# A change to a kernel

A Trainium2 kernel in raw Bass for eight cores. Each change is traced through the code before it is run; then its result is given, and at the end why.

## The inputs

From the reference program:

~~~python
D_MODEL = 2048
BATCH = 4
SEQ = 4096
DEPTH = 1
POOL_WIDTH = D_MODEL // 2
POOL_WINDOWS = (2, 4, 8, 16)
N_POOL_GROUPS = len(POOL_WINDOWS)
POOL_GROUP = POOL_WIDTH // N_POOL_GROUPS
CONV_WIDTH = D_MODEL // 2
CONV_KERNEL = 31
D_FF = ((8 * D_MODEL // 3 + 255) // 256) * 256
N_BRANCHES = 2
IN_WIDTH = POOL_WIDTH + 2 * CONV_WIDTH + N_BRANCHES * D_MODEL
FFN_RESIDUAL_WEIGHT = 0.5
EPS = 1e-6
kernel_name = "gated_pool_conformer_macaron_block"
def setup_inputs(seed: int = 0) -> dict:
    key = jax.random.key(seed)
    ks = jax.random.split(key, 24)
    f32 = jnp.float32
    def nrm(k, shape, fan_in, scale=1.0):
        return (jax.random.normal(k, shape, f32) * (scale * fan_in ** -0.5)).astype(f32)
    def gain(k, shape):
        return (1.0 + 0.02 * jax.random.normal(k, shape, f32)).astype(f32)
    L = DEPTH
    return {
        "x": jax.random.normal(ks[0], (BATCH, SEQ, D_MODEL), f32),
        "ffn1_norm": gain(ks[1], (L, D_MODEL)),
        "ffn1_w_in": nrm(ks[2], (L, D_MODEL, 2 * D_FF), D_MODEL),
        "ffn1_w_out": nrm(ks[3], (L, D_FF, D_MODEL), D_FF),
        "mix_norm": gain(ks[4], (L, D_MODEL)),
        "w_in": nrm(ks[5], (L, D_MODEL, IN_WIDTH), D_MODEL),
        "b_in": (0.02 * jax.random.normal(ks[6], (L, IN_WIDTH), f32)).astype(f32),
        "pool_w_grp": nrm(ks[7], (L, N_POOL_GROUPS, POOL_GROUP, POOL_GROUP), POOL_GROUP),
        "pool_scale": gain(ks[8], (L, POOL_WIDTH)),
        "pool_w_proj": nrm(ks[9], (L, POOL_WIDTH, D_MODEL), POOL_WIDTH),
        "conv_dw": nrm(ks[10], (L, CONV_KERNEL, CONV_WIDTH), CONV_KERNEL),
        "conv_b": (0.02 * jax.random.normal(ks[11], (L, CONV_WIDTH), f32)).astype(f32),
        "conv_ln_g": gain(ks[12], (L, CONV_WIDTH)),
        "conv_ln_b": (0.02 * jax.random.normal(ks[13], (L, CONV_WIDTH), f32)).astype(f32),
        "conv_w_proj": nrm(ks[14], (L, CONV_WIDTH, D_MODEL), CONV_WIDTH),
        "w_out": nrm(ks[15], (L, D_MODEL, D_MODEL), D_MODEL),
        "ffn2_norm": gain(ks[16], (L, D_MODEL)),
        "ffn2_w_in": nrm(ks[17], (L, D_MODEL, 2 * D_FF), D_MODEL),
        "ffn2_w_out": nrm(ks[18], (L, D_FF, D_MODEL), D_FF),
        "final_norm": gain(ks[19], (D_MODEL,)),
    }
~~~

## The kernel

This version passes the check below. Parts that the changes do not touch are left out, as marked.

~~~python
from contextlib import ExitStack
import numpy as np
import concourse.bass as bass
import concourse.mybir as mybir
from concourse.bass_utils import run_bass_kernel_spmd
F32 = mybir.dt.float32
BF16 = mybir.dt.bfloat16
AF = mybir.ActivationFunctionType
ALU = mybir.AluOpType
D = 2048
DFF = 5632
NKD = D // 128
NKF = DFF // 128
SEQ = 4096
BATCH = 4
TOK_CORE = 2048
T = 1024
HALO = 32
WCOL = T + HALO
NT = TOK_CORE // T
POOLW = 1024
CONVW = 1024
KCONV = 31
INW = POOLW + 2 * CONVW + 2 * D
EPS = 1e-6
RING = 4
NBANK = 8
PE, ACT, DVE, POOL, SP = "tensor", "scalar", "vector", "gpsimd", "sync"
ENGS = (PE, ACT, DVE, POOL, SP)
# ... lines 30 to 32 left out
C_NF = C_N3 + NKD
C_BIN = C_NF + NKD
C_PSC = C_BIN + INW // 128
C_CVB = C_PSC + 8
C_LNG = C_CVB + 8
C_LNB = C_LNG + 8
C_CVK = C_LNB + 8
C_MASK = C_CVK + 8 * KCONV
C_EPS = C_MASK + 1
C_INVC = C_EPS + 1
NCST = C_INVC + 4 * HALO
class Buf:
    __slots__ = ("name", "w", "r")
    def __init__(self, name):
        self.name = name
        self.w = None
        self.r = []
class Prog:
    def __init__(self, nc, stack, dry=False):
        self.nc = nc
        self.stack = stack
        self.dry = dry
        self.q = {e: [] for e in ENGS}
        self.sems = {}
        self.cnt = {}
        self.seen = {e: {} for e in ENGS}
        for e in ENGS:
            self.newsem(e)
        self.n_ops = 0
    def newsem(self, key):
        if not self.dry:
            self.sems[key] = self.stack.enter_context(self.nc.semaphore("s_" + str(key)))
        self.cnt[key] = 0
        return key
    def _deps(self, eng, reads, writes):
        need = {}
        def add(tok, raw):
            if tok is None:
                return
            key, val, teng = tok
            if teng == eng and key == eng and eng == PE:
                return
            if need.get(key, 0) < val:
                need[key] = val
# ... lines 77 to 83 left out
        for key, val in need.items():
# ... lines 85 to 87 left out
        return out
    def op(self, eng, fn, reads=(), writes=(), semkey=None, incval=1):
        if self.dry:
            return None
        waits = self._deps(eng, reads, writes)
        key = semkey if semkey is not None else eng
        self.cnt[key] += incval
        tok = (key, self.cnt[key], eng)
        sems = self.sems
        sem = sems[key]
        def emit(e, waits=waits, fn=fn, sem=sem, incval=incval):
            for k, v in waits:
                e.wait_ge(sems[k], v)
            fn(e).then_inc(sem, incval)
        self.q[eng].append(emit)
        self.n_ops += 1
        for b in writes:
            b.w = tok
            b.r = []
        for b in reads:
            b.r.append(tok)
        return tok
    def wait_for(self, eng, bufs):
        if self.dry:
            return
        waits = self._deps(eng, bufs, ())
        sems = self.sems
        def emit(e, waits=waits):
            for k, v in waits:
                e.wait_ge(sems[k], v)
        self.q[eng].append(emit)
    def emit_all(self):
        with self.nc.Block() as block:
            for ename in ENGS:
                lst = self.q[ename]
                if not lst:
                    continue
                def body(e, lst=lst):
                    for f in lst:
                        f(e)
                getattr(block, ename)(body)
THIRDS = [(0, 352), (352, 704), (704, 1056)]
HALVES = [(32, 544), (544, 1056)]
PG = 528
NPG = NKF
class WStream:
    def __init__(self, P, ring):
        self.P = P
        self.ring = ring
        self.n = 0
        self.bufs = [Buf(f"ring{i}") for i in range(RING)]
        self.semk = [P.newsem(f"ring{i}") for i in range(RING)]
        self.early = []
    def get(self, wt, k0, nk, c0, gate=()):
        if self.early:
            return self.early.pop(0)
        s = self.n % RING
        self.n += 1
        src = wt[k0 * 128:(k0 + nk) * 128, c0:c0 + 256].rearrange("(kc p) c -> p kc c", p=128)
        dst = self.ring[s]
        self.P.op(POOL, lambda e, dst=dst, src=src, nk=nk: e.dma_start(out=dst[:, 0:nk, :], in_=src),
                  reads=list(gate), writes=[self.bufs[s]], semkey=self.semk[s], incval=16)
        return s
def emit_program(nc, st, dr):
    P = Prog(nc, st)
    def sb(name, shape, dt):
        return st.enter_context(nc.sbuf_tensor(name, shape, dt))
    H = sb("H", [128, NKD, WCOL], BF16)
    BIG = sb("BIG", [128, NPG * PG], F32)
    SG = sb("SG", [128, 8 * PG], F32)
    CST = sb("CST", [128, NCST], F32)
    ONES = sb("ONES", [128, 128], F32)
    NTMP = 4
    TMP = [sb(f"TMP{i}", [128, WCOL], F32) for i in range(NTMP)]
    RS = sb("RS", [128, WCOL], F32)
    ACC = sb("ACC", [128, WCOL], F32)
    ACC2 = sb("ACC2", [128, WCOL], F32)
    GH = sb("GH", [128, 8, HALO], F32)
    UH = sb("UH", [128, 8, 16], F32)
    ring = [sb(f"ring{i}", [128, 16, 256], BF16) for i in range(RING)]
    banks = [st.enter_context(nc.psum_tensor(f"bank{i}", [128, 512], F32)) for i in range(NBANK)]
    W = WStream(P, ring)
    ACTB = BIG[:].bitcast(BF16).rearrange("p (c w) -> p c w", w=WCOL)
    GC = BIG[:, 0:20 * PG].rearrange("p (c w) -> p c w", w=WCOL)
    SGBF = SG[:].bitcast(BF16).rearrange("p (c w) -> p c w", w=WCOL)
    XS = SG[:].rearrange("p (c w) -> p c w", w=WCOL)
    XHV = H[:].rearrange("p c w -> p (c w)").bitcast(F32).rearrange("p (c w) -> p c w", w=WCOL)
    BIGX = BIG[:].rearrange("p (c w) -> p c w", w=WCOL)
# ... lines 176 to 179 left out
    b_CST, b_ONES = Buf("CST"), Buf("ONES")
    SEGB = [0, 352, 368, 512, 544, 704, 880, 1024, 1056]
    b_RSs = [Buf(f"RS{q}") for q in range(len(SEGB) - 1)]
    b_ACCs = [Buf(f"ACCs{q}") for q in range(len(SEGB) - 1)]
    b_ACC2, b_GH, b_UH = Buf("ACC2"), Buf("GH"), Buf("UH")
    b_ACC = b_ACCs
    b_bank = [Buf(f"bank{i}") for i in range(NBANK)]
    def seg(bufs, lo, hi):
        return [b for q, b in enumerate(bufs) if SEGB[q] < hi and SEGB[q + 1] > lo]
    def rsb(lo, hi):
        return seg(b_RSs, lo, hi)
    def gcb(s):
        return [pg[2 * s], pg[2 * s + 1]]
    def xsb(s):
        return [sgp[2 * s], sgp[2 * s + 1]]
    def merged(j):
        return ACTB[:, 20 + j, :]
    def pld(j):
        return ACTB[:, 36 + j, :]
    def sgb(j):
        return SGBF[:, j, :] if j < 8 else ACTB[:, 28 + j, :]
    def sgb_b(j):
        return [sgp[j]] if j < 8 else [pg[28 + j]]
    def uslot(s):
        return BIG[:, (20 + 4 * s) * PG:(24 + 4 * s) * PG].rearrange("p (c w) -> p c w", w=WCOL)
    def uslot_b(s):
        return pg[20 + 4 * s:24 + 4 * s]
    def ptile(s):
        return BIG[:, (28 + 4 * s) * PG:(32 + 4 * s) * PG].rearrange("p (c w) -> p c w", w=WCOL)
    def ptile_b(s):
        return pg[28 + 4 * s:32 + 4 * s]
    CNPG = [12, 13, 14, 15, 16, 17, 18, 19]
    CSLOT = [8, 9, 0, 1, 2, 3, 4, 5]
    state = {"bank": 0, "tmp": 0, "pe": 0.0, "tm": (0.0, 0.0)}
    held = set()
    def nbank():
        i = state["bank"]
        while i in held:
            i = (i + 1) % NBANK
        state["bank"] = (i + 1) % NBANK
        return i
    def ntmp():
        i = state["tmp"]
        state["tmp"] = (i + 1) % NTMP
        return i
    def cst(c):
        return CST[:, c:c + 1]
    def tl(pieces, i):
        if len(pieces) == 3:
            return pieces[i]
        return (i * 528, i * 528 + 512)
    def tlb(t, pieces, i):
        if len(pieces) == 3:
            return b_T[t][2 * i:2 * i + 2]
        return b_T[t][3 * i:3 * i + 3]
    P.op(SP, lambda e: e.dma_start(out=CST[:], in_=dr["cst"]), writes=[b_CST], semkey=P.newsem("cload"), incval=16)
    P.op(DVE, lambda e: e.memset(ONES[:], 1.0), writes=[b_ONES])
    xT, outT = dr["xT"], dr["outT"]
    dx = {k: [Buf(f"{k}_{j}") for j in range(NKD)] for k in ("x2", "x3", "x4")}
    b_out = [Buf(f"out{j}") for j in range(NKD)]
    sem_slot = {}
    def slot_sem(kind, s):
        if (kind, s) not in sem_slot:
            sem_slot[(kind, s)] = P.newsem(f"{kind}{s}")
        return sem_slot[(kind, s)]
    def load(dst, dst_b, src, src_b, key):
        P.op(SP, lambda e: e.dma_start(out=dst, in_=src), reads=src_b, writes=dst_b, semkey=key, incval=16)
    def rows(t, j):
        return t[j * 128:(j + 1) * 128, :]
    def mm_group(dsts, s, kb, nk, nkc, m, rhs, pieces):
        def mm(e):
            ins = None
            for kc in range(nk):
                k = kb + kc
                for (lo, hi), d in zip(pieces, dsts):
                    ins = e.matmul(banks[d][:, 0:hi - lo], ring[s][:, kc, m * 128:(m + 1) * 128], rhs(k)[:, lo:hi],
                                   start=(k == 0), stop=(k == nkc - 1))
            return ins
        return mm
    def proj(wt, nkc, c0, rhs, rb, pieces, stream=False, order=None, mid=None):
        dst = [[nbank() for _ in pieces] for m in range(2)]
        step = sum(max(hi - lo, 60) / 2400.0 + 0.0022 for lo, hi in pieces)
        for kb in range(0, nkc, 16):
            nk = min(16, nkc - kb)
            s = W.get(wt, kb, nk, c0)
            if stream:
                ks = order if order is not None else list(range(nk))
                for q, kc in enumerate(ks):
                    def mm(e, s=s, kc=kc, q=q):
                        ins = None
                        for m in range(2):
                            for (lo, hi), d in zip(pieces, dst[m]):
                                ins = e.matmul(banks[d][:, 0:hi - lo], ring[s][:, kc, m * 128:(m + 1) * 128],
                                               rhs(kc)[:, lo:hi], start=(q == 0), stop=(q == nkc - 1))
                        return ins
                    P.op(PE, mm, reads=[W.bufs[s]] + rb(kc), writes=[b_bank[d] for m in range(2) for d in dst[m]])
                    if mid is not None and q in mid:
                        mid[q](dst)
                state["pe"] += 2 * nk * step
                state["tm"] = (state["pe"], state["pe"])
            else:
                deps = [b for k in range(kb, kb + nk) for b in rb(k)]
                tm = []
                for m in range(2):
                    P.op(PE, mm_group(dst[m], s, kb, nk, nkc, m, rhs, pieces), reads=[W.bufs[s]] + deps,
                         writes=[b_bank[d] for d in dst[m]])
                    state["pe"] += nk * step
                    tm.append(state["pe"])
                state["tm"] = tuple(tm)
        return dst
    def rhs_H(k):
        return H[:, k, :]
    def hb(k):
        return [b_H[k]]
    class Finish:
        def __init__(self, acc, b_acc, n, dst, b_dst, lo0):
            self.acc, self.b_acc, self.n, self.dst, self.b_dst, self.lo0 = acc, b_acc, n, dst, b_dst, lo0
            self.at = []
        def mm(self, lo, hi, bnk, off):
            P.op(PE, lambda e: e.matmul(banks[bnk][:, off:off + hi - lo], ONES[:], self.acc[:, lo:hi],
                                        start=True, stop=True),
                 reads=self.b_acc + [b_ONES], writes=[b_bank[bnk]])
            self.at.append((lo, hi, bnk, off))
        def main(self):
            if self.lo0 == 0:
                pcs = [(0, 512), (512, 1024)]
            else:
                pcs = HALVES
            for lo, hi in pcs:
                self.mm(lo, hi, nbank(), 0)
        def rest(self, bnk):
            if self.lo0 == 0:
                self.mm(1024, 1056, bnk, 352)
        def root(self, p0, p1):
            cuts = [0, 352, 512, 704, 1024, 1056] if self.lo0 == 0 else [32, 288, 544, 800, 1056]
            for lo, hi in zip(cuts, cuts[1:]) if p0 == self.lo0 else ():
                a, z, bnk, off = next(q for q in self.at if q[0] <= lo and hi <= q[1])
                b_d = seg(self.b_dst, lo, hi)
                P.op(ACT, lambda e, lo=lo, hi=hi, bnk=bnk, o=off + lo - a: e.activation(
                    out=self.dst[:, lo:hi], in_=banks[bnk][:, o:o + hi - lo], func=AF.Sqrt, bias=cst(C_EPS),
                    scale=1.0 / self.n), reads=[b_bank[bnk], b_CST], writes=b_d + ([b_bank[bnk]] if off else []))
            for lo, hi in zip(cuts, cuts[1:]):
                if lo < p0 or hi > p1:
                    continue
                b_d = seg(self.b_dst, lo, hi)
                P.op(DVE, lambda e, lo=lo, hi=hi: e.reciprocal(out=self.dst[:, lo:hi], in_=self.dst[:, lo:hi]),
                     reads=b_d, writes=b_d)
    def stats_rs(acc, b_acc, lo):
        f = Finish(acc, b_acc, D, RS, b_RSs, lo)
        return {11: lambda dst: f.main(), 15: lambda dst: f.rest(dst[0][0])}, f.root
    class Stats:
        def __init__(self, acc, b_acc, lo, cg):
            self.acc, self.b_acc, self.lo, self.cg = acc, b_acc, lo, cg
            self.k = 0
            self.first = None
            self.pend = []
        def flush(self):
            lo = self.lo
            n = WCOL - lo
            for t in self.pend:
                if self.k == 0:
                    self.first = t
                else:
                    if self.k == 1:
                        in0, in0b = TMP[self.first][:, 0:n], b_T[self.first]
                    else:
                        in0, in0b = self.acc[:, lo:WCOL], self.b_acc
                    P.op(DVE, lambda e, t=t, in0=in0: e.tensor_tensor(out=self.acc[:, lo:WCOL], in0=in0,
                                                                     in1=TMP[t][:, 0:n], op=ALU.add),
                         reads=in0b + b_T[t], writes=self.b_acc)
                self.k += 1
            self.pend = []
        def feed(self, j, x, xb, h_dve=False):
            lo = self.lo
            n = WCOL - lo
            t = ntmp()
            P.op(ACT, lambda e: e.activation(out=TMP[t][:, 0:n], in_=x[:, lo:WCOL], func=AF.Square),
                 reads=xb, writes=b_T[t])
            if self.cg is not None:
                cg = self.cg + j
                if h_dve:
                    P.op(DVE, lambda e: e.tensor_scalar(out=H[:, j, lo:WCOL], in0=x[:, lo:WCOL], scalar1=cst(cg),
                                                        scalar2=None, op0=ALU.mult),
                         reads=xb + [b_CST], writes=[b_H[j]])
                else:
                    P.op(ACT, lambda e: e.activation(out=H[:, j, lo:WCOL], in_=x[:, lo:WCOL], func=AF.Copy,
                                                     scale=cst(cg)), reads=xb + [b_CST], writes=[b_H[j]])
            self.pend.append(t)
    def ffn_in(w_in, pieces, stats0, hooks):
        for b in range(NKF // 2):
            dg = proj(w_in, NKD, b * 256, rhs_H, hb, pieces, stream=(b == 0), mid=stats0[0] if b == 0 else None)
            ts = [ntmp(), ntmp()]
            if b == 0:
                work = [(m, i) for i in range(len(pieces)) for m in range(2)]
            else:
                work = [(m, i) for m in range(2) for i in range(len(pieces))]
            for m, i in work:
                lo, hi = pieces[i]
                if b == 0 and m == 0:
                    stats0[1](lo, hi)
                a, z = tl(pieces, i)
                t = ts[m]
                tb = tlb(t, pieces, i)
                P.op(DVE, lambda e, t=t, a=a, z=z, lo=lo, hi=hi, d=dg[m][i]: e.tensor_tensor(
                    out=TMP[t][:, a:z], in0=banks[d][:, 0:hi - lo], in1=RS[:, lo:hi], op=ALU.mult),
                    reads=[b_bank[dg[m][i]]] + rsb(lo, hi), writes=tb)
                P.op(ACT, lambda e, t=t, a=a, z=z: e.activation(out=TMP[t][:, a:z], in_=TMP[t][:, a:z], func=AF.Silu),
                     reads=tb, writes=tb)
            du = proj(w_in, NKD, DFF + b * 256, rhs_H, hb, pieces)
            for m in range(2):
                for i in range(len(pieces)):
                    lo, hi = pieces[i]
                    a, z = tl(pieces, i)
                    t = ts[m]
                    tb = tlb(t, pieces, i)
                    P.op(DVE, lambda e, t=t, a=a, z=z, lo=lo, hi=hi, d=du[m][i]: e.tensor_tensor(
                        out=TMP[t][:, a:z], in0=banks[d][:, 0:hi - lo], in1=TMP[t][:, a:z], op=ALU.mult),
                        reads=[b_bank[du[m][i]]] + tb, writes=tb)
                for i in range(len(pieces)):
                    lo, hi = pieces[i]
                    a, z = tl(pieces, i)
                    t = ts[m]
                    tb = tlb(t, pieces, i)
                    j = 2 * b + m
                    P.op(DVE, lambda e, t=t, a=a, z=z, lo=lo, hi=hi, j=j: e.tensor_tensor(
                        out=ACTB[:, j, lo:hi], in0=TMP[t][:, a:z], in1=RS[:, lo:hi], op=ALU.mult),
                        reads=tb + rsb(lo, hi), writes=[pg[j]])
            if b in hooks:
                hooks[b]()
    def out_stage(wt, nkc, rhs, rb, pieces, scale, home, x_load, x_store, stats, side=None, ahead=4, stream=False):
        lo = pieces[0][0]
        for cb in range(NKD // 2):
            dy = proj(wt, nkc, cb * 256, rhs, rb, pieces, stream=stream and cb == 0)
            stats.flush()
            for m in range(2):
                j = 2 * cb + m
                x, xb, _ = home(j)
                for i, (a, z) in enumerate(pieces):
                    P.op(DVE, lambda e, x=x, a=a, z=z, d=dy[m][i]: e.scalar_tensor_tensor(
                        out=x[:, a:z], in0=banks[d][:, 0:z - a], scalar=scale, in1=x[:, a:z],
                        op0=ALU.mult, op1=ALU.add), reads=[b_bank[dy[m][i]]] + xb, writes=xb)
                stats.feed(j, x, xb)
            for m in range(2):
                x_store(2 * cb + m)
            for m in range(2):
                if 2 * cb + m + ahead < NKD:
                    x_load(2 * cb + m + ahead)
            if side is not None:
                side(cb)
        stats.flush()
    def store_to(name, home, lo=HALO):
        def f(j):
            x, xb, key = home(j)
            P.op(SP, lambda e: e.dma_start(out=rows(dr[name], j)[:, lo:WCOL], in_=x[:, lo:WCOL]), reads=xb,
                 writes=[dx[name][j]], semkey=slot_sem("st_", key), incval=16)
        return f
    def load_from(name, home, lo=HALO):
        def f(j):
            x, xb, key = home(j)
            load(x[:, lo:WCOL], xb, rows(dr[name], j)[:, lo:WCOL], [dx[name][j]], slot_sem("ld_", key))
        return f
    def load_input(ti, home, late=()):
        def f(j):
            x, xb, key = home(j)
            if ti == 0:
                load(x[:, 0:WCOL], xb, xT[j * 128:(j + 1) * 128, 0:WCOL], list(late), slot_sem("ld_", key))
            else:
                c0 = HALO + ti * T
                load(x[:, HALO:WCOL], xb, xT[j * 128:(j + 1) * 128, c0:c0 + T], [], slot_sem("ld_", key))
        return f
    def home4(j):
        s = j % 4
        return XS[:, s, :], xsb(s), f"xs{s}"
    def home2(base):
        def f(j):
            s = base + j % 2
            return XS[:, s, :], xsb(s), f"xs{s}"
        return f
    def home_last(j):
        if 4 <= j < 12:
            c = j - 4
            return XHV[:, c, :], [b_H[2 * c], b_H[2 * c + 1]], f"xh{c}"
        if j < 4:
            x, xb = [(RS[:], b_RSs), (ACC2[:], [b_ACC2]), (TMP[2][:], b_T[2]), (TMP[3][:], b_T[3])][j]
            return x, xb, f"xl{j}"
        s = j % 4
        return XS[:, s, :], xsb(s), f"xs{s}"
    def home_big(j):
        return BIGX[:, j, :], [pg[2 * j], pg[2 * j + 1]], f"xb{j}"
    def home_x2(j):
        if j >= 12:
            return home4(j)
        return BIGX[:, 10 + j, :], [pg[20 + 2 * j], pg[21 + 2 * j]], f"xb{10 + j}"
    def mixer(ti, pieces, stats0):
        first = ti == 0
        lo0 = pieces[0][0]
        cv = {"n": 0, "ready": 0, "t": 0.0}
        state["pe"] = 0.0
        def conv_op():
# ... lines 479 to 485 left out
            if i == 0:
                P.op(DVE, lambda e: e.tensor_scalar(
                    out=c[:, HALO:WCOL], in0=g[:, 2:2 + T], scalar1=cst(C_CVK + j * KCONV), scalar2=cst(C_CVB + j),
                    op0=ALU.mult, op1=ALU.add), reads=gb + [b_CST], writes=cb_)
            else:
                P.op(DVE, lambda e: e.scalar_tensor_tensor(
                    out=c[:, HALO:WCOL], in0=g[:, 2 + i:2 + i + T], scalar=cst(C_CVK + j * KCONV + i),
                    in1=c[:, HALO:WCOL], op0=ALU.mult, op1=ALU.add), reads=gb + cb_ + [b_CST], writes=cb_)
        def until(t):
            while cv["n"] < 2 * KCONV * cv["ready"] and cv["t"] + 1.3 <= t + 0.6:
                conv_op()
                cv["t"] += 1.3
            cv["t"] = max(cv["t"], t)
        def dve(cost, t):
            until(t)
            cv["t"] += cost
        def sig(b_out, out, d, n, cbias):
            P.op(ACT, lambda e: e.activation(out=out, in_=banks[d][:, 0:n], func=AF.Sigmoid, bias=cst(cbias)),
                 reads=[b_bank[d], b_CST], writes=b_out)
        ld2 = load_from("x2", home_x2, lo0)
        for j in range(12):
            ld2(j)
        ORD = [12, 13, 14, 15] + list(range(12))
        for b in range(4):
            da = proj(dr["w_in"], NKD, POOLW + b * 256, rhs_H, hb, pieces, stream=(b in (0, 2)),
                      order=ORD if b == 2 else None, mid=stats0[0] if b == 0 else None)
            tm = state["tm"]
            if b == 0:
                cv["t"] = state["pe"] + 2.0
                work = [(m, i) for i in range(len(pieces)) for m in range(2)]
            else:
                work = [(m, i) for m in range(2) for i in range(len(pieces))]
            for m, i in work:
                j = 2 * b + m
                lo, hi = pieces[i]
                if b == 0 and m == 0:
                    stats0[1](lo, hi)
                if b < 2:
                    dve(0.66, tm[m])
                    P.op(DVE, lambda e, j=j, lo=lo, hi=hi, d=da[m][i]: e.tensor_tensor(
                        out=GC[:, j, lo:hi], in0=banks[d][:, 0:hi - lo], in1=RS[:, lo:hi], op=ALU.mult),
                        reads=[b_bank[da[m][i]]] + rsb(lo, hi), writes=gcb(j))
                else:
                    P.op(ACT, lambda e, j=j, lo=lo, hi=hi, d=da[m][i]: e.activation(
                        out=GC[:, j, lo:hi], in_=banks[d][:, 0:hi - lo], func=AF.Identity, bias=cst(C_BIN + 8 + j)),
                        reads=[b_bank[da[m][i]], b_CST], writes=gcb(j))
            dg = proj(dr["w_in"], NKD, POOLW + CONVW + b * 256, rhs_H, hb, pieces, stream=(b == 1),
                      order=ORD if b == 1 else None)
            tm = state["tm"]
            def normalise(ks):
                for k in ks:
                    x, xb, _ = home_x2(k)
                    dve(1.28, tm[0] - 13.0)
                    P.op(DVE, lambda e, x=x, k=k: e.scalar_tensor_tensor(
                        out=H[:, k, lo0:WCOL], in0=x[:, lo0:WCOL], scalar=cst(C_N2 + k), in1=RS[:, lo0:WCOL],
                        op0=ALU.mult, op1=ALU.mult), reads=xb + rsb(lo0, WCOL) + [b_CST], writes=[b_H[k]])
            if b == 1:
                normalise(ORD[:10])
            ts = [ntmp(), ntmp()]
            for m in range(2):
                j = 2 * b + m
                for i, (lo, hi) in enumerate(pieces):
                    a, z = tl(pieces, i)
                    tb = tlb(ts[m], pieces, i)
                    if b < 2:
                        dve(0.65, tm[m])
                        P.op(DVE, lambda e, t=ts[m], a=a, z=z, lo=lo, hi=hi, d=dg[m][i]: e.tensor_tensor(
                            out=TMP[t][:, a:z], in0=banks[d][:, 0:hi - lo], in1=RS[:, lo:hi], op=ALU.mult),
                            reads=[b_bank[dg[m][i]]] + rsb(lo, hi), writes=tb)
                        P.op(ACT, lambda e, t=ts[m], a=a, z=z, j=j: e.activation(
                            out=TMP[t][:, a:z], in_=TMP[t][:, a:z], func=AF.Sigmoid, bias=cst(C_BIN + 16 + j)),
                            reads=tb + [b_CST], writes=tb)
                    else:
                        sig(tb, TMP[ts[m]][:, a:z], dg[m][i], hi - lo, C_BIN + 16 + j)
# ... lines 560 to 583 left out
        def pool_windows(gi, t0):
# ... lines 585 to 601 left out
            PL = ACTB[:, 36 + j0:38 + j0, :]
# ... lines 603 to 618 left out
        def pool_mix(gi):
            j0 = 2 * gi
            wt = dr["pool_w_grp"]
            dm = proj(wt[gi * 256:(gi + 1) * 256, :], 2, 0, lambda k: pld(j0 + k), lambda k: [pg[36 + j0 + k]], HALVES)
            for m in range(2):
                for i, (lo, hi) in enumerate(HALVES):
                    P.op(ACT, lambda e, m=m, lo=lo, hi=hi, d=dm[m][i]: e.activation(
                        out=pld(j0 + m)[:, lo:hi], in_=banks[d][:, 0:hi - lo], func=AF.Copy, scale=cst(C_PSC + j0 + m)),
                        reads=[b_bank[dm[m][i]], b_CST], writes=[pg[36 + j0 + m]])
# ... lines 628 to 650 left out
        def gate_a(cb):
            dga = proj(dr["w_in"], NKD, POOLW + 2 * CONVW + cb * 256, rhs_H, hb, HALVES)
            ts = [ntmp(), ntmp()]
            for m in range(2):
                j = 2 * cb + m
                for i, (lo, hi) in enumerate(HALVES):
                    a, z = tl(HALVES, i)
                    sig(tlb(ts[m], HALVES, i), TMP[ts[m]][:, a:z], dga[m][i], hi - lo, C_BIN + 24 + j)
            return ts
# ... lines 660 to 676 left out
        def cc(j):
            return GC[:, CSLOT[j], :]
        def ccb(j):
            return gcb(CSLOT[j])
        def mean_mm(js):
            for i, (lo, hi) in enumerate(HALVES):
                for j in js:
                    P.op(PE, lambda e, j=j, lo=lo, hi=hi, d=bk[i]: e.matmul(banks[d][:], ONES[:], cc(j)[:, lo:hi],
                                                                           start=(j == 0), stop=(j == 7)),
                         reads=ccb(j) + [b_ONES], writes=[b_bank[bk[i]]])
        def gate_b(cb, m, dgb):
            j = 2 * cb + m
            for i, (lo, hi) in enumerate(HALVES):
                sig(sgb_b(j), sgb(j)[:, lo:hi], dgb[m][i], hi - lo, C_BIN + 40 + j)
# ... lines 691 to 706 left out
        def gb7(m):
            P.op(PE, mm_group(dgb[m], s_gb, 0, NKD, NKD, m, rhs_H, HALVES),
                 reads=[W.bufs[s_gb]] + b_H, writes=[b_bank[d] for d in dgb[m]])
        def centre(i):
            lo, hi = HALVES[i]
            for j in range(8):
                P.op(DVE, lambda e, j=j: e.scalar_tensor_tensor(
                    out=cc(j)[:, lo:hi], in0=banks[bk[i]][:], scalar=-1.0 / CONVW, in1=cc(j)[:, lo:hi],
                    op0=ALU.mult, op1=ALU.add), reads=[b_bank[bk[i]]] + ccb(j), writes=[b_ch[j][i]])
        tsq = []
        def square(i, j):
            lo, hi = HALVES[i]
            if j % 2 == 0:
                tsq.append(ntmp())
            t = tsq[-1]
            a, z = tl(HALVES, j % 2)
            tb = tlb(t, HALVES, j % 2)
            P.op(ACT, lambda e: e.activation(out=TMP[t][:, a:z], in_=cc(j)[:, lo:hi], func=AF.Square),
                 reads=[b_ch[j][i]], writes=tb)
            return t, a, z, tb
        def sumsq(i, at):
            for j in range(8):
                t, a, z, tb = at[j]
                P.op(PE, lambda e, t=t, a=a, z=z, j=j: e.matmul(banks[sq[i]][:], ONES[:], TMP[t][:, a:z],
                                                               start=(j == 0), stop=(j == 7)),
                     reads=tb + [b_ONES], writes=[b_bank[sq[i]]])
        def root_act(i):
            lo, hi = HALVES[i]
            for lo in (lo, lo + 256):
                P.op(ACT, lambda e, lo=lo, o=lo - HALVES[i][0]: e.activation(
                    out=ACC[:, lo:lo + 256], in_=banks[sq[i]][:, o:o + 256], func=AF.Sqrt, bias=cst(C_EPS),
                    scale=1.0 / CONVW), reads=[b_bank[sq[i]], b_CST], writes=seg(b_ACCs, lo, lo + 256))
        def scale(i):
            lo, hi = HALVES[i]
            for q in (lo, lo + 256):
                b_d = seg(b_ACCs, q, q + 256)
                P.op(DVE, lambda e, q=q: e.reciprocal(out=ACC[:, q:q + 256], in_=ACC[:, q:q + 256]), reads=b_d, writes=b_d)
            for j in range(8):
                P.op(DVE, lambda e, j=j: e.tensor_tensor(out=cc(j)[:, lo:hi], in0=cc(j)[:, lo:hi], in1=ACC[:, lo:hi],
                                                         op=ALU.mult),
                     reads=[b_ch[j][i]] + seg(b_ACCs, lo, hi), writes=[b_ch[j][i]])
        CNV = [ACTB[:, 12 + j, :] for j in range(4)]
        CNV += [ACC2[:].bitcast(BF16)[:, q * WCOL:(q + 1) * WCOL] for q in range(2)]
        CNV += [RS[:].bitcast(BF16)[:, q * WCOL:(q + 1) * WCOL] for q in range(2)]
        b_own = [[pg[12 + j]] for j in range(4)] + [[b_ACC2]] * 2 + [b_RSs] * 2
        b_cn = [[Buf(f"cn{j}_{i}") for i in range(2)] for j in range(8)]
        def silu(i):
            lo, hi = HALVES[i]
            for j in range(8):
                P.op(ACT, lambda e, j=j: e.activation(out=CNV[j][:, lo:hi], in_=cc(j)[:, lo:hi], func=AF.Silu,
                                                      bias=cst(C_LNB + j), scale=cst(C_LNG + j)),
                     reads=[b_ch[j][i], b_CST] + ccb(j), writes=[b_cn[j][i]] + (b_own[j] if i == 0 and j in (0, 1, 2, 3, 4, 6) else []))
        gb7(0)
        centre(0)
# ... lines 761 to 766 left out
        root_act(0)
        scale(0)
        gate_b(7, 1, dgb)
        sumsq(1, at1)
        silu(0)
        root_act(1)
        scale(1)
        silu(1)
        held.clear()
        def bb_mm(s, cb, i, m):
            lo, hi = HALVES[i]
            d = nbank()
            def mm(e):
                ins = None
                for k in range(8):
                    ins = e.matmul(banks[d][:], ring[s][:, k, m * 128:(m + 1) * 128], CNV[k][:, lo:hi],
                                   start=(k == 0), stop=(k == 7))
                return ins
            P.op(PE, mm, reads=[W.bufs[s]] + [b_cn[k][i] for k in range(8)] + cn_all, writes=[b_bank[d]])
            return d
        def bb_out(cb, i, m, d):
            lo, hi = HALVES[i]
            j = 2 * cb + m
            t = ntmp()
            a, z = tl(HALVES, i)
            tb = tlb(t, HALVES, i)
            P.op(DVE, lambda e: e.tensor_tensor(out=TMP[t][:, a:z], in0=banks[d][:], in1=sgb(j)[:, lo:hi], op=ALU.mult),
                 reads=[b_bank[d]] + sgb_b(j), writes=tb)
            P.op(DVE, lambda e: e.tensor_tensor(out=merged(j)[:, lo:hi], in0=TMP[t][:, a:z], in1=merged(j)[:, lo:hi],
                                                op=ALU.add), reads=tb + [pg[20 + j]], writes=[pg[20 + j]])
        cn_all = [b for q in (0, 1, 2, 3) for b in [pg[12 + q]]] + [b_ACC2] + b_RSs
        for c0 in (0, 4):
            ss = [W.get(dr["conv_w_proj"], 0, 8, (c0 + q) * 256) for q in range(4)]
            order = [(q, i, m) for i in range(2) for q in range(4) for m in range(2)] if c0 == 0 else \
                [(q, i, m) for q in range(4) for m in range(2) for i in range(2)]
            for q, i, m in order:
                bb_out(c0 + q, i, m, bb_mm(ss[q], c0 + q, i, m))
        ld = load_from("x2", home4)
        for j in range(4):
            ld(j)
        sx = Stats(ACC, b_ACC, HALO, C_N3)
        out_stage(dr["w_out"], NKD, merged, lambda k: [pg[20 + k]], HALVES, 1.0, home4, ld, store_to("x3", home4), sx,
                  stream=True)
    def acts(k):
        return ACTB[:, k, :]
    def acts_b(k):
        return [pg[k]]
    def last_out(wt, ti):
        PA, PB = (HALO, 704), (704, WCOL)
        b_x = [[Buf(f"fx{j}_{p}") for p in range(2)] for j in range(NKD)]
        part = [PA, PB]
        cutsA = [(HALO, 368), (368, 704)]
        cnt = {"t": 0, "n": 0, 0: 0, 1: 0}
        pend = []
        def otmp():
            t = cnt["t"]
            cnt["t"] = 1 - t
            return t
        def add_up():
            for t, lo, hi, ps in pend:
                tb = b_T[t]
                if cnt["n"] == 0:
                    P.op(DVE, lambda e, t=t, lo=lo, hi=hi: e.tensor_copy(out=ACC[:, lo:hi], in_=TMP[t][:, lo:hi]),
                         reads=tb, writes=seg(b_ACCs, lo, hi))
                else:
                    P.op(DVE, lambda e, t=t, lo=lo, hi=hi: e.tensor_tensor(
                        out=ACC[:, lo:hi], in0=ACC[:, lo:hi], in1=TMP[t][:, lo:hi], op=ALU.add),
                        reads=tb + seg(b_ACCs, lo, hi), writes=seg(b_ACCs, lo, hi))
                cnt["n"] += 1
            pend.clear()
        def evict(j, ps, lo, hi, d):
            x, xb, _ = home_last(j)
            P.op(DVE, lambda e: e.scalar_tensor_tensor(
                out=x[:, lo:hi], in0=banks[d][:, 0:hi - lo], scalar=0.5, in1=x[:, lo:hi], op0=ALU.mult, op1=ALU.add),
                reads=[b_bank[d]] + xb, writes=[b_x[j][p] for p in ps])
        def square(j, ps, lo, hi):
            x = home_last(j)[0]
            t = otmp()
            P.op(ACT, lambda e: e.activation(out=TMP[t][:, lo:hi], in_=x[:, lo:hi], func=AF.Square),
                 reads=[b_x[j][p] for p in ps], writes=b_T[t])
            pend.append((t, lo, hi, ps))
# ... lines 848 to 855 left out
        add_up()
        def products(slots, pieces, mid=None):
            dst = [[nbank() for _ in pieces] for m in range(2)]
            for q, (s, kb, nk) in enumerate(slots):
                deps = [b for k in range(kb, kb + nk) for b in acts_b(k)]
                for m in range(2):
                    P.op(PE, mm_group(dst[m], s, kb, nk, NKF, m, acts, pieces), reads=[W.bufs[s]] + deps,
                         writes=[b_bank[d] for d in dst[m]])
                if mid is not None and q == 0:
                    mid()
            return dst
        def fetch(cb):
            return [(W.get(wt, kb, min(16, NKF - kb), cb * 256), kb, min(16, NKF - kb)) for kb in range(0, NKF, 16)]
        def settle(cb, p, dst, pieces):
            for m in range(2):
                j = 2 * cb + m
                for i, (a, z) in enumerate(pieces):
                    evict(j, (p,), a, z, dst[m][i])
                square(j, (p,), *part[p])
                add_up()
        def sums(pieces):
            at = []
            for lo, hi in pieces:
                d = nbank()
                P.op(PE, lambda e, lo=lo, hi=hi, d=d: e.matmul(banks[d][:, 0:hi - lo], ONES[:], ACC[:, lo:hi],
                                                               start=True, stop=True),
                     reads=seg(b_ACCs, lo, hi) + [b_ONES], writes=[b_bank[d]])
                at.append(d)
            return at
        def finish(p, pieces, at):
            for (lo, hi), d in zip(pieces, at):
                P.op(ACT, lambda e, lo=lo, hi=hi, d=d: e.activation(
                    out=ACC[:, lo:hi], in_=banks[d][:, 0:hi - lo], func=AF.Sqrt, bias=cst(C_EPS), scale=1.0 / D),
                    reads=[b_bank[d], b_CST], writes=seg(b_ACCs, lo, hi))
            for lo, hi in pieces:
                P.op(DVE, lambda e, lo=lo, hi=hi: e.reciprocal(out=ACC[:, lo:hi], in_=ACC[:, lo:hi]),
                     reads=seg(b_ACCs, lo, hi), writes=seg(b_ACCs, lo, hi))
            lo, hi = part[p]
            for j in range(NKD):
                x = home_last(j)[0]
                P.op(DVE, lambda e, x=x, j=j: e.scalar_tensor_tensor(
                    out=x[:, lo:hi], in0=x[:, lo:hi], scalar=cst(C_NF + j), in1=ACC[:, lo:hi],
                    op0=ALU.mult, op1=ALU.mult), reads=[b_x[j][p]] + seg(b_ACCs, lo, hi) + [b_CST], writes=[b_x[j][p]])
                ob = Buf(f"outl{j}_{p}")
                b_last.append(ob)
                P.op(SP, lambda e, x=x, j=j: e.dma_start(
                    out=outT[j * 128:(j + 1) * 128, ti * T + lo - HALO:ti * T + hi - HALO], in_=x[:, lo:hi]),
                    reads=[b_x[j][p]], writes=[ob], semkey=P.newsem(f"sl{j}_{p}"), incval=16)
        b_last = []
        pa = [(HALO, 368), (368, 704)]
        s6 = fetch(6)
        settle(6, 0, products(s6, pa), pa)
        s7 = fetch(7)
        d7 = products(s7, pa)
        settle(7, 0, d7, pa)
        box = []
        d7b = products(s7, [PB], mid=lambda: box.extend(sums(pa)))
        finish(0, pa, box)
        settle(7, 1, d7b, [PB])
        s6 = fetch(6)
        d6b = products(s6, [PB])
        settle(6, 1, d6b, [PB])
        pb = [(704, 880), (880, WCOL)]
        finish(1, pb, sums(pb))
        P.wait_for(SP, b_last + b_out)
    early = [W.get(dr["ffn1_w_in"], 0, NKD, 0)]
    for j in range(NKD):
        load_input(0, home_big, [] if j < 2 else [W.bufs[0]])(j)
    early += [W.get(dr["ffn1_w_in"], 0, NKD, c0, home_big(NKD - 1)[1]) for c0 in (DFF, 256, DFF + 256)]
    W.early = early
    s0 = Stats(ACC2, [b_ACC2], 0, C_N1)
    for j in range(NKD):
        s0.feed(j, *home_big(j)[:2], h_dve=(j % 2 == 0))
        if j % 2 == 1:
            s0.flush()
    s0.flush()
    fin = None
    for ti in range(NT):
        last = ti == NT - 1
        pieces = THIRDS if ti == 0 else HALVES
        lo = pieces[0][0]
        hooks = {}
        if fin is not None:
            hooks[0] = fin[0]
            for q in range(NKD):
                hooks[1 + q] = (lambda q=q, fin=fin: fin[1](q))
        li = load_input(ti, home4, [pg[NKF - 12]])
        def pre(li=li):
            for j in range(4):
                li(j)
        hooks[NKF // 2 - 2] = pre
        ffn_in(dr["ffn1_w_in"], pieces, stats_rs(ACC2, [b_ACC2], lo), hooks)
        sx = Stats(ACC, b_ACC, lo, C_N2)
        out_stage(dr["ffn1_w_out"], NKF, acts, acts_b, pieces, 0.5, home4, li, store_to("x2", home4, lo), sx)
        mixer(ti, pieces, stats_rs(ACC, b_ACC, lo))
        hooks = {}
        st_in = stats_rs(ACC, b_ACC, HALO)
        if not last:
            hx = home2(0)
            l3 = load_from("x3", hx)
            hn = home2(2)
            ln = load_input(ti + 1, hn)
            def pre(l3=l3, ln=ln):
                for j in range(2):
                    l3(j)
                for j in range(2):
                    ln(j)
            hooks[NKF // 2 - 2] = pre
            ffn_in(dr["ffn2_w_in"], HALVES, st_in, hooks)
            sf = Stats(ACC, b_ACC, HALO, None)
            sn = Stats(ACC2, [b_ACC2], HALO, C_N1)
            def side(cb, sn=sn, ln=ln, hn=hn):
                sn.flush()
                for m in range(2):
                    sn.feed(2 * cb + m, *hn(2 * cb + m)[:2])
                for m in range(2):
                    if 2 * cb + m + 2 < NKD:
                        ln(2 * cb + m + 2)
                if cb == 7:
                    sn.flush()
            out_stage(dr["ffn2_w_out"], NKF, acts, acts_b, HALVES, 0.5, hx, l3, store_to("x4", hx), sf, side=side, ahead=2)
            l4 = load_from("x4", home4)
            def fin_a(l4=l4):
                f = Finish(ACC, b_ACC, D, ACC, b_ACC, HALO)
                f.main()
                f.root(HALO, WCOL)
                for j in range(4):
                    l4(j)
            def fin_b(j, ti=ti, l4=l4):
                x, xb, key = home4(j)
                P.op(DVE, lambda e: e.scalar_tensor_tensor(
                    out=x[:, HALO:WCOL], in0=x[:, HALO:WCOL], scalar=cst(C_NF + j), in1=ACC[:, HALO:WCOL],
                    op0=ALU.mult, op1=ALU.mult), reads=xb + b_ACC + [b_CST], writes=xb)
                P.op(SP, lambda e: e.dma_start(out=outT[j * 128:(j + 1) * 128, ti * T:(ti + 1) * T], in_=x[:, HALO:WCOL]),
                     reads=xb, writes=[b_out[j]], semkey=slot_sem("so_", key), incval=16)
                if j + 4 < NKD:
                    l4(j + 4)
            fin = (fin_a, fin_b)
        else:
            l3 = load_from("x3", home_last)
            def pre(l3=l3):
                for j in range(12, NKD):
                    l3(j)
            hooks[NKF // 2 - 2] = pre
            ffn_in(dr["ffn2_w_in"], HALVES, st_in, hooks)
            for j in range(12):
                l3(j)
            last_out(dr["ffn2_w_out"], ti)
    P.emit_all()
    return P
def build_nc():
    nc = bass.Bass("TRN2", target_bir_lowering=False)
    ntok = NT * T
    dr = {}
    def din(name, shape):
        dr[name] = nc.dram_tensor(name, list(shape), F32, kind="ExternalInput").ap()
    din("xT", (D, HALO + ntok))
    din("cst", (128, NCST))
    din("ffn1_w_in", (D, 2 * DFF))
    din("ffn1_w_out", (DFF, D))
    din("w_in", (D, INW))
    din("pool_w_grp", (POOLW, 256))
    din("pool_w_proj", (POOLW, D))
    din("conv_w_proj", (CONVW, D))
    din("w_out", (D, D))
    din("ffn2_w_in", (D, 2 * DFF))
    din("ffn2_w_out", (DFF, D))
    dr["outT"] = nc.dram_tensor("outT", [D, ntok], F32, kind="ExternalOutput").ap()
    for k in ("x2", "x3", "x4"):
        dr[k] = nc.dram_tensor(k, [D, WCOL], F32, kind="Internal").ap()
# ... lines 1026 to 1030 left out
    def put(col, vec):
        n = vec.shape[0] // 128
        c[:, col:col + n] = vec.reshape(n, 128).T
# ... lines 1034 to 1082 left out
_NC_CACHE = {}
def kernel(**inputs):
    if "nc" not in _NC_CACHE:
        _NC_CACHE["nc"] = build_nc()
    nc = _NC_CACHE["nc"]
    maps = make_in_maps(inputs, 8)
    res = run_bass_kernel_spmd(nc, maps, core_ids=list(range(8)))
    out = np.empty((BATCH, SEQ, D), np.float32)
    for c in range(8):
        b, hf = divmod(c, 2)
        out[b, hf * TOK_CORE:(hf + 1) * TOK_CORE, :] = res.results[c]["outT"].T
    return out
~~~

## The check

Each version is built for the chip and then run in the instruction-level simulator with its race detector on. The run must end, and the outputs must be finite and agree with the reference within bounds. A version can fail by a data race, a semaphore race, a deadlock, NaN or inf, wrong values, a read of memory that it has not written, or a refusal by the build. The simulator fills memory that was never written with NaN and refuses most reads of bytes that still belong to an earlier tile.

## Change 1, to the kernel above

~~~diff
--- before.py
+++ after.py
@@ -242,8 +242,8 @@
         if (kind, s) not in sem_slot:
             sem_slot[(kind, s)] = P.newsem(f"{kind}{s}")
         return sem_slot[(kind, s)]
-    def load(dst, dst_b, src, src_b, key):
-        P.op(SP, lambda e: e.dma_start(out=dst, in_=src), reads=src_b, writes=dst_b, semkey=key, incval=16)
+    def load(dst, dst_b, src, src_b, key, eng=SP):
+        P.op(eng, lambda e: e.dma_start(out=dst, in_=src), reads=src_b, writes=dst_b, semkey=key, incval=16)
     def rows(t, j):
         return t[j * 128:(j + 1) * 128, :]
     def mm_group(dsts, s, kb, nk, nkc, m, rhs, pieces):
@@ -295,6 +295,7 @@
         def __init__(self, acc, b_acc, n, dst, b_dst, lo0):
             self.acc, self.b_acc, self.n, self.dst, self.b_dst, self.lo0 = acc, b_acc, n, dst, b_dst, lo0
             self.at = []
+            self.cuts = [0, 352, 512, 704, 1024, 1056] if lo0 == 0 else [32, 288, 544, 800, 1056]
         def mm(self, lo, hi, bnk, off):
             P.op(PE, lambda e: e.matmul(banks[bnk][:, off:off + hi - lo], ONES[:], self.acc[:, lo:hi],
                                         start=True, stop=True),
@@ -307,26 +308,23 @@
                 pcs = HALVES
             for lo, hi in pcs:
                 self.mm(lo, hi, nbank(), 0)
-        def rest(self, bnk):
+        def rest(self):
             if self.lo0 == 0:
-                self.mm(1024, 1056, bnk, 352)
-        def root(self, p0, p1):
-            cuts = [0, 352, 512, 704, 1024, 1056] if self.lo0 == 0 else [32, 288, 544, 800, 1056]
-            for lo, hi in zip(cuts, cuts[1:]) if p0 == self.lo0 else ():
+                self.mm(1024, 1056, self.at[0][2], 0)
+        def roots(self, tail):
+            for lo, hi in zip(self.cuts, self.cuts[1:]):
+                if (lo >= 1024) != tail:
+                    continue
                 a, z, bnk, off = next(q for q in self.at if q[0] <= lo and hi <= q[1])
                 b_d = seg(self.b_dst, lo, hi)
                 P.op(ACT, lambda e, lo=lo, hi=hi, bnk=bnk, o=off + lo - a: e.activation(
                     out=self.dst[:, lo:hi], in_=banks[bnk][:, o:o + hi - lo], func=AF.Sqrt, bias=cst(C_EPS),
-                    scale=1.0 / self.n), reads=[b_bank[bnk], b_CST], writes=b_d + ([b_bank[bnk]] if off else []))
-            for lo, hi in zip(cuts, cuts[1:]):
-                if lo < p0 or hi > p1:
-                    continue
-                b_d = seg(self.b_dst, lo, hi)
+                    scale=1.0 / self.n), reads=[b_bank[bnk], b_CST], writes=b_d)
                 P.op(DVE, lambda e, lo=lo, hi=hi: e.reciprocal(out=self.dst[:, lo:hi], in_=self.dst[:, lo:hi]),
                      reads=b_d, writes=b_d)
-    def stats_rs(acc, b_acc, lo):
+    def stats_rs(acc, b_acc, lo, q=6):
         f = Finish(acc, b_acc, D, RS, b_RSs, lo)
-        return {11: lambda dst: f.main(), 15: lambda dst: f.rest(dst[0][0])}, f.root
+        return {q: lambda dst: (f.main(), f.roots(False)), q + 3: lambda dst: (f.rest(), f.roots(True))}, None
     class Stats:
         def __init__(self, acc, b_acc, lo, cg):
             self.acc, self.b_acc, self.lo, self.cg = acc, b_acc, lo, cg
@@ -375,8 +373,6 @@
                 work = [(m, i) for m in range(2) for i in range(len(pieces))]
             for m, i in work:
                 lo, hi = pieces[i]
-                if b == 0 and m == 0:
-                    stats0[1](lo, hi)
                 a, z = tl(pieces, i)
                 t = ts[m]
                 tb = tlb(t, pieces, i)
@@ -438,11 +434,11 @@
             x, xb, key = home(j)
             load(x[:, lo:WCOL], xb, rows(dr[name], j)[:, lo:WCOL], [dx[name][j]], slot_sem("ld_", key))
         return f
-    def load_input(ti, home, late=()):
+    def load_input(ti, home, late=(), eng=SP):
         def f(j):
             x, xb, key = home(j)
             if ti == 0:
-                load(x[:, 0:WCOL], xb, xT[j * 128:(j + 1) * 128, 0:WCOL], list(late), slot_sem("ld_", key))
+                load(x[:, 0:WCOL], xb, xT[j * 128:(j + 1) * 128, 0:WCOL], list(late), slot_sem("lp_" if eng == POOL else "ld_", key), eng)
             else:
                 c0 = HALO + ti * T
                 load(x[:, HALO:WCOL], xb, xT[j * 128:(j + 1) * 128, c0:c0 + T], [], slot_sem("ld_", key))
@@ -518,8 +514,6 @@
             for m, i in work:
                 j = 2 * b + m
                 lo, hi = pieces[i]
-                if b == 0 and m == 0:
-                    stats0[1](lo, hi)
                 if b < 2:
                     dve(0.66, tm[m])
                     P.op(DVE, lambda e, j=j, lo=lo, hi=hi, d=da[m][i]: e.tensor_tensor(
@@ -799,8 +793,23 @@
             ss = [W.get(dr["conv_w_proj"], 0, 8, (c0 + q) * 256) for q in range(4)]
             order = [(q, i, m) for i in range(2) for q in range(4) for m in range(2)] if c0 == 0 else \
                 [(q, i, m) for q in range(4) for m in range(2) for i in range(2)]
+            for g in ((0, 1), (2, 3)) if c0 == 0 else ():
+                lo, hi = HALVES[0]
+                qm = [(q, m) for q in g for m in range(2)]
+                ds = [nbank() for _ in qm]
+                for k in range(8):
+                    def mm(e, k=k, ss=ss, qm=qm, ds=ds, lo=lo, hi=hi):
+                        ins = None
+                        for (q, m), d in zip(qm, ds):
+                            ins = e.matmul(banks[d][:], ring[ss[q]][:, k, m * 128:(m + 1) * 128], CNV[k][:, lo:hi],
+                                           start=(k == 0), stop=(k == 7))
+                        return ins
+                    P.op(PE, mm, reads=[W.bufs[ss[q]] for q in g] + [b_cn[k][0]] + b_own[k], writes=[b_bank[d] for d in ds])
+                for (q, m), d in zip(qm, ds):
+                    bb_out(q, 0, m, d)
             for q, i, m in order:
-                bb_out(c0 + q, i, m, bb_mm(ss[q], c0 + q, i, m))
+                if c0 > 0 or i > 0:
+                    bb_out(c0 + q, i, m, bb_mm(ss[q], c0 + q, i, m))
         ld = load_from("x2", home4)
         for j in range(4):
             ld(j)
@@ -918,11 +927,10 @@
         pb = [(704, 880), (880, WCOL)]
         finish(1, pb, sums(pb))
         P.wait_for(SP, b_last + b_out)
-    early = [W.get(dr["ffn1_w_in"], 0, NKD, 0)]
+    W.early = [W.get(dr["ffn1_w_in"], 0, NKD, 0)]
+    ld0 = load_input(0, home_big, eng=POOL)
     for j in range(NKD):
-        load_input(0, home_big, [] if j < 2 else [W.bufs[0]])(j)
-    early += [W.get(dr["ffn1_w_in"], 0, NKD, c0, home_big(NKD - 1)[1]) for c0 in (DFF, 256, DFF + 256)]
-    W.early = early
+        ld0(j)
     s0 = Stats(ACC2, [b_ACC2], 0, C_N1)
     for j in range(NKD):
         s0.feed(j, *home_big(j)[:2], h_dve=(j % 2 == 0))
@@ -944,7 +952,7 @@
             for j in range(4):
                 li(j)
         hooks[NKF // 2 - 2] = pre
-        ffn_in(dr["ffn1_w_in"], pieces, stats_rs(ACC2, [b_ACC2], lo), hooks)
+        ffn_in(dr["ffn1_w_in"], pieces, stats_rs(ACC2, [b_ACC2], lo, 11 if ti == 0 else 6), hooks)
         sx = Stats(ACC, b_ACC, lo, C_N2)
         out_stage(dr["ffn1_w_out"], NKF, acts, acts_b, pieces, 0.5, home4, li, store_to("x2", home4, lo), sx)
         mixer(ti, pieces, stats_rs(ACC, b_ACC, lo))
@@ -978,7 +986,7 @@
             def fin_a(l4=l4):
                 f = Finish(ACC, b_ACC, D, ACC, b_ACC, HALO)
                 f.main()
-                f.root(HALO, WCOL)
+                f.roots(False)
                 for j in range(4):
                     l4(j)
             def fin_b(j, ti=ti, l4=l4):
~~~

### Trace

1. The hunks, in order.
 - `load`: gains `eng=SP`, so the issuing queue can be chosen.
 - `Finish`: `cuts` becomes a member. `rest` now writes bank `self.at[0][2]` at offset 0. `root` becomes `roots(tail)`, with each Sqrt followed directly by its reciprocal.
 - `stats_rs`: the hooks sit at `q` and `q + 3` and emit the roots too. The second member is `None`.
 - `ffn_in` and `mixer`: the calls `stats0[1](lo, hi)` are removed.
 - `load_input`: gains `eng`, with semaphore kind `lp_` on POOL.
 - `conv_w_proj` products: for c0 = 0, half 0, eight outputs run as two groups of four banks, one PE op per k.
 - Start: one early weight fetch, sixteen x loads on POOL, no gates.
 - `ffn_in` call: hook 11 for ti = 0, otherwise 6. `fin_a` calls `roots(False)`.

2. Does any caller still use the removed member? The printed users of `stats0` take `stats0[0]` as `mid`, and both `stats0[1]` calls are gone. The only other `root` user, `fin_a`, was changed. `proj` runs `mid[q](dst)` only when `stream` is set. ffn_in b = 0 and mixer b = 0 both stream with nkc = 16, so q takes 0 to 15. Hooks 6 and 9, or 11 and 14, all fire.

3. Which banks does `main` take inside the stream? With THIRDS, `dst` takes six consecutive banks, say 0 to 5. `main` takes 6 and 7, and the counter returns to 0. With HALVES, `dst` takes 0 to 3 and `main` takes 4 and 5. `held` is cleared before the products in each mixer, so outside it nothing is skipped. The open accumulation groups in `dst` therefore share no bank with a `start=True` sum. This matters because by the Trainium skill's PSUM page a first matmul clears the written bits of its whole bank in the quadrants it writes.

4. Does `rest` destroy a value? It writes bank 6, columns 0 to 31, after the ACT roots for (0,352) and (352,512) have read that bank. Those roots are listed with `reads=[b_bank[bnk], b_CST]`, so they are in `b.r` when `rest` declares `writes=[b_bank[bnk]]`. PE waits for them. The tail root then finds (1024, 1056, 6, 0), computes `o = 0 + 1024 - 1024 = 0` and reads `banks[6][:, 0:32]`. The bank has no DVE reader in this phase: DVE's reciprocal touches only `dst` in SBUF. The old extra write on the bank guarded a `dst` bank that DVE also read, and that sharing is gone.

5. Are all columns of RS produced before use?
 - For lo0 = 0, `roots(False)` handles 0-352, 352-512, 512-704 and 704-1024, and `roots(True)` handles 1024-1056.
 - For lo0 = 32, all four cuts start below 1024. The last, (800, 1056), lies inside (544, 1056). `roots(True)` does nothing.
 - The first readers are emitted after the stream and list `rsb(lo, hi)`, whose last writer is the reciprocal. Where cuts share a segment, as (32,288) and (288,544) share 0-352, the second Sqrt waits for the first reciprocal: slower, with the same values.

6. Is RS or the sum buffer still in use when the root comes early? RS as CNV[6] and CNV[7] is read by PE ops that list `b_RSs`, so a later Sqrt waits. In `fin_a` source and destination are both ACC. Both `mm` ops are emitted before `roots(False)` and read all of `b_acc`, so each Sqrt write waits for them. For lo0 = 0 the tail sum reads ACC2 or ACC after `roots(False)`, but that wrote RS, so columns 1024-1055 of the sum are intact.

7. Can the early hook deadlock? PE at q = 6 waits for the sum buffer's DVE adds, emitted before the projection, and for old readers of two banks, also emitted earlier. ACT's Sqrt waits only for PE's sums. Each wait names an op emitted earlier, so the order of emission is a valid order of execution.

8. The new grouped products. For c0 = 0, `ss` holds four ring slots, all distinct. Group (0,1) takes four banks and group (2,3) the other four. Each k writes four banks with `start=(k == 0)`, `stop=(k == 7)`, one group per bank. k = 0 waits for slots, old bank readers and `b_cn[0][0]`. A middle k such as 4 reads its own pair, here `b_cn[4][0]` and `b_ACC2`. The ACT writes are `CNV[j][:, lo:hi]` with `b_cn[j][i]`, so each read is covered. `silu(1)` writes columns 544-1055 while these read 32-543.

9. Do the ops with fewer owner buffers lose protection against later overwrite? Each op lists its own owner: pages 12 to 15, `b_ACC2` or `b_RSs`. A later writer of those bytes meets that token. Owners 5 and 7 coincide with 4 and 6, whose silu writes claimed them.

10. Is every output computed once? The groups give (q, 0, m) for q = 0..3 and m = 0, 1. The remaining loop at c0 = 0 takes only i = 1, eight products, and at c0 = 4 all sixteen. `bb_out(q, 0, m, d)` equals the old `c0 + q` with c0 = 0. The deferred `mm` binds `k, ss, qm, ds, lo, hi` as defaults, so emission at the end sees correct values. `CNV` is not rebound. New mixer locals `g, k, ds` could matter only to a late-bound use in omitted lines. conv_op is partly left out, and the verdict does not rest on it.

11. The x loads on POOL. Source and destination are both F32 and plain, 128 rows of 4224 bytes, legal from GpSimd. The destinations are pages 0 to 31, never written before, and no wait is owed. Feeds read `home_big(j)` with those buffers and wait for `lp_xb{j}` at 16. Could `ld_xb10` to `ld_xb15`, later used by `home_x2` from SP, mix with these? The distinct kind `lp_` keeps each semaphore to one queue and one DMA.

12. How many semaphores now? Engines 5, ring 4, cload 1, `st_` 4, `ld_xs` 4, `ld_xb10` to `ld_xb21` 12, `ld_xh` 8, `ld_xl` 4, `so_` 4, `sl` 32, `lp_` 16: 94, under the 256 on the core, of which some are reserved.

13. The removed gates. The old waits on `W.bufs[0]` and on page 31 only paced the DMAs. `W.get` fills slot 0 early. The first proj pops it, and the next calls use slots 1, 2, 3, then slot 0 again, whose write waits for the b = 0 matmuls. No fetch is skipped or doubled.

14. Weighing: no fault was found. The riskiest new access is the tail sum written over a bank the roots have just read, inside an open stream. It is closed by `reads=[b_bank[bnk], b_CST]` in `roots` against `writes=[b_bank[bnk]]` in `mm`. The next is the per-k product read of CNV, closed by `[b_cn[k][0]] + b_own[k]`. The forecast is that the version runs to the end with matching values.

Verdict before the run: it passes the check (chance of passing: 91 in 100).

### Result

The version passed the check. It also gave the right result on a Trainium2 chip.

## Why change 1 passed

A near version failed with a data race:

~~~text
RaceCondition: Single-core race (core 0)
READ(ring2) without proper synchronization with prior op WRITE(ring2) that updates s_ring2 to 448, but this READ only waited on s_ring2 >= 432. The prior op is SDMA packets on SWDGE queue 0 (qPoolDynamic) engines 0,1,2,3,4,5,6,7,8,9,10,11,12,13,14,15 (#126 on engine 0).
Prior Instruction I-34183 :  PL DMACopy out=[dt.bfloat16@ring2_set:[[4096, 128], [256, 8], [1, 256]]] in=[dt.float32@conv_w_proj_set+512:[[2048, 128], [262144, 8], [1, 256]]] queue=qPoolDynamic mode=Copy oob_is_err=True cce_op=AluOpType.bypass single_packet=False ant_dge_precooked=False  update:S[s_ring2]+=16
[cut]
~~~

From that version to this one:

~~~diff
--- before.py
+++ after.py
@@ -799,5 +799,5 @@
                 ds = [nbank() for _ in qm]
                 for k in range(8):
-                    def mm(e, k=k):
+                    def mm(e, k=k, ss=ss, qm=qm, ds=ds, lo=lo, hi=hi):
                         ins = None
                         for (q, m), d in zip(qm, ds):
~~~

The easiest place to break was the new per-k `mm` closure. `P.op` only appends `emit`; `fn(e)` runs in `emit_all`, after every loop has ended. Names not bound as defaults are therefore read at their last values, while waits and declared banks were computed when the op was recorded. The line `def mm(e, k=k, ss=ss, qm=qm, ds=ds, lo=lo, hi=hi):` keeps each matmul on the slots and banks it declared.

The near version bound only `k`. At emission `qm` and `ds` held group (2, 3)'s values, so group (0, 1)'s ops read `ring[ss[2]]` and `ring[ss[3]]` while waiting for slots `ss[0]` and `ss[1]`. The message fits: the write is `conv_w_proj_set+512`, column 2 * 256, so q = 2 at c0 = 0, filling ring2 and raising `s_ring2` to 448. The read had waited only for 432, one increment of 16 earlier. The reading instruction is not printed; group (0, 1) is likely.

The rebinding of `ss` at c0 = 4 does no harm by itself: four gets on `RING = 4` return the same slots. The wrong banks through `ds` would likely spoil values too (not run). The deciding rule comes from the code; the message shows its effect.

The trace in hindsight. The forecast was right. Step 10 decided it: "binds `k, ss, qm, ds, lo, hi` as defaults" is exactly what separates the two versions, though step 14 ranked the tail sum as riskiest.

Step 13 misstates a gate: "on page 31". `home_big(NKD - 1)[1]` is `[pg[30], pg[31]]`, two pages; the conclusion stands.

Step 7 is wrong in "ACT's Sqrt waits only for PE's sums". The Sqrt also declares `writes=b_d` and reads `b_CST`, so it can wait for earlier readers and writers of its destination segments, as steps 5 and 6 say. Those are all emitted earlier too, so the finding of no deadlock stands.

The recount of 94 semaphores holds, as do the eight and sixteen remaining products. Step 10 left open late-bound uses in omitted lines; the pass shows none that spoils this run. The pass on the chip also supports the reused bank in step 4 and the POOL loads in step 11.

To carry over. When a change adds a closure that is recorded in a loop and run only at emission, check that every loop-varying name it uses is bound at recording, so that it touches the slots and banks its waits were computed for.
